# A change to a kernel

A Trainium2 kernel in Tile. Each change is traced through the code before it is run; then its result is given, and at the end why.

## The inputs

From the reference program:

~~~python
D_MODEL = 1024
BATCH = 1
SEQ = 256
DEPTH = 1
CHUNK = 64
Q_BLOCK = 128
N_HEADS = 8
Q_LORA = 256
KV_LORA = 128
QK_NOPE = 64
QK_ROPE = 32
V_HEAD = 64
QK_HEAD = QK_NOPE + QK_ROPE
ROPE_THETA = 10000.0
CONV_WIDTH = 512
CONV_K = 3
N_EXPERTS = 32
TOP_K = 4
D_EXPERT = 1024
SWIGLU_LIMIT = 7.0
SWIGLU_ALPHA = 1.702
MOE_BLOCK = 256
RMS_EPS = 1e-6
IN_SPLITS = (Q_LORA, KV_LORA, QK_ROPE, CONV_WIDTH, CONV_WIDTH, CONV_WIDTH, D_MODEL, D_MODEL)
IN_WIDTH = Q_LORA + KV_LORA + QK_ROPE + 3 * CONV_WIDTH + 2 * D_MODEL
kernel_name = 'hybrid_mla_shortconv_moe_adaln_block'
_drawn_inputs = setup_inputs
def setup_inputs(seed: int = 0) -> dict:
    key = jax.random.key(seed)
    ks = jax.random.split(key, 24)
    f32 = jnp.float32
    L, D = DEPTH, D_MODEL
    def nrm(k, shape, scale):
        return jax.random.normal(k, shape, f32) * scale
    x = jax.random.normal(ks[0], (BATCH, SEQ, D), f32)
    c = jax.random.normal(ks[1], (BATCH, D), f32)
    offsets = jax.random.randint(ks[2], (BATCH, 1), 0, 4096, dtype=jnp.int32)
    positions = offsets + jnp.arange(SEQ, dtype=jnp.int32)[None, :]
    return {
        'x': x,
        'c': c,
        'positions': positions,
        'w_ada': nrm(ks[3], (L, D, 6 * D), 0.5 * D ** -0.5),
        'b_ada': nrm(ks[4], (L, 6 * D), 0.01),
        'norm_mix_g': 1.0 + nrm(ks[5], (L, D), 0.05),
        'w_in': nrm(ks[6], (L, D, IN_WIDTH), D ** -0.5),
        'q_norm_g': 1.0 + nrm(ks[7], (L, Q_LORA), 0.05),
        'w_uq': nrm(ks[8], (L, Q_LORA, N_HEADS * QK_HEAD), Q_LORA ** -0.5),
        'kv_norm_g': 1.0 + nrm(ks[9], (L, KV_LORA), 0.05),
        'w_ukv': nrm(ks[10], (L, KV_LORA, N_HEADS * (QK_NOPE + V_HEAD)), KV_LORA ** -0.5),
        'w_up_attn': nrm(ks[11], (L, N_HEADS * V_HEAD, D), (N_HEADS * V_HEAD) ** -0.5),
        'conv_w': nrm(ks[12], (L, CONV_K, CONV_WIDTH), CONV_K ** -0.5),
        'w_up_conv': nrm(ks[13], (L, CONV_WIDTH, D), CONV_WIDTH ** -0.5),
        'w_o': nrm(ks[14], (L, D, D), D ** -0.5),
        'norm_ffn_g': 1.0 + nrm(ks[15], (L, D), 0.05),
        'router_w': nrm(ks[16], (L, D, N_EXPERTS), D ** -0.5),
        'router_b': nrm(ks[17], (L, N_EXPERTS), 0.01),
        'w_gu': nrm(ks[18], (L, N_EXPERTS, D, 2 * D_EXPERT), D ** -0.5),
        'b_gu': nrm(ks[19], (L, N_EXPERTS, 2 * D_EXPERT), 0.01),
        'w_down': nrm(ks[20], (L, N_EXPERTS, D_EXPERT, D), D_EXPERT ** -0.5),
        'b_down': nrm(ks[21], (L, N_EXPERTS, D), 0.01),
        'norm_final_g': 1.0 + nrm(ks[22], (D,), 0.05),
    }
def setup_inputs(seed=0):
    import zlib
    import numpy as np
    out = dict(_drawn_inputs(seed))
    spreads = {}
    factors = {'b_ada': 2.834,
     'q_norm_g': 8.0,
     'kv_norm_g': 7.693,
     'router_b': 18.072,
     'b_gu': 44.879,
     'b_down': 55.45,
     'norm_ffn_g': 3.156}
    for name, (base, spread) in spreads.items():
        noise = np.random.default_rng([zlib.crc32(name.encode()), seed]).standard_normal(out[name].shape)
        drawn = base * np.exp(spread * noise) if base else spread * noise
        out[name] = __import__('jax').numpy.asarray(drawn.astype(out[name].dtype))
    for name, factor in factors.items():
        out[name] = (out[name] * factor).astype(out[name].dtype)
    return out
~~~

## The kernel

This version passes the check below.

~~~python
import math
from contextlib import ExitStack
import concourse.bass as bass
import concourse.tile as tile
from concourse import mybir
from concourse.masks import make_identity
from concourse._compat import with_exitstack
F32 = mybir.dt.float32
F32R = mybir.dt.float32r
I32 = mybir.dt.int32
AF = mybir.ActivationFunctionType
ALU = mybir.AluOpType
AX = mybir.AxisListType
P = 128
D = 1024
T = 256
NT = 2
NQ = 8
H = 8
DN = 64
DR = 32
DQK = 96
DV = 64
QL = 256
KVL = 128
CW = 512
NE = 32
TOPK = 4
DE = 1024
CAP = 64
WIN = 4000
EPS = 1e-6
LIMIT = 7.0
ALPHA = 1.702
NEG = -1.0e30
MARK = 3.0e38
NSLOT = 20
INV_FREQ = [1.0, 0.5623413324356079, 0.3162277638912201, 0.17782793939113617, 0.10000000149011612,
            0.05623412877321243, 0.03162277862429619, 0.017782794311642647, 0.009999999776482582,
            0.005623413249850273, 0.003162277862429619, 0.0017782794311642647, 0.0010000000474974513,
            0.000562341301701963, 0.0003162277862429619, 0.00017782794020604342]
TWO_PI_1 = 6.28125
TWO_PI_2 = 0.0019350051879882812
TWO_PI_3 = 2 * math.pi - TWO_PI_1 - TWO_PI_2
ROUND = 12582912.0
PI_DN = 3.1415925
def ap_of(a, offset, dims):
    return bass.AP(tensor=a.tensor, offset=a.offset + offset, ap=dims)
@with_exitstack
def block_kernel(ctx, tc, x, c, positions, w_ada, b_ada, norm_mix_g, w_in, q_norm_g, w_uq, kv_norm_g,
                 w_ukv, w_up_attn, conv_w, w_up_conv, w_o, norm_ffn_g, router_w, router_b, w_gu, b_gu,
                 w_down, b_down, norm_final_g, out, dbg=None):
    nc = tc.nc
    V, S, G, TE = nc.vector, nc.scalar, nc.gpsimd, nc.tensor
    load = nc.sync.dma_start
    def show(name, t):
        if dbg is not None and name in dbg:
            nc.gpsimd.dma_start(dbg[name], t)
    keep = ctx.enter_context(tc.tile_pool(name="keep", bufs=1))
    slots = ctx.enter_context(tc.tile_pool(name="slots", bufs=NSLOT))
    mm = ctx.enter_context(tc.tile_pool(name="mm", bufs=4, space=bass.MemoryType.PSUM))
    ctx.enter_context(tc.manual_schedule())
    def slot(shape, name="wslot", dtype=F32):
        t = slots.tile([P, 2048], dtype, name=name, tag="wslot")
        n = 1
        for s in shape:
            n *= s
        t = t[:, :n]
        if len(shape) == 2:
            t = t.rearrange("p (a b) -> p a b", b=shape[1])
        elif len(shape) == 3:
            t = t.rearrange("p (a b c) -> p a b c", b=shape[1], c=shape[2])
        return t
    def mmt():
        return mm.tile([P, 512], F32, name="mm")
    cT = keep.tile([P, 8], F32, name="cT")
    S.dma_start(cT, c.rearrange("o (p j) -> p (o j)", j=8))
    def ada0_chunk(j):
        w = slot([2048])
        load(w, ap_of(w_ada, j * 6 * D, [[8 * 6 * D, P], [1, 2048]]))
        return w
    ada0 = [ada0_chunk(j) for j in range(4)]
    xs = slot([NT, D], "xs")
    load(xs, x.rearrange("o (i p) d -> p (o i) d", p=P))
    ada0 += [ada0_chunk(j) for j in range(4, 8)]
    pvec = keep.tile([32, P], F32, name="pvec")
    G.memset(pvec, 0.0)
    S.dma_start(pvec[0:8], norm_mix_g.rearrange("o (q p) -> (o q) p", p=P))
    S.dma_start(pvec[8:16], norm_ffn_g.rearrange("o (q p) -> (o q) p", p=P))
    S.dma_start(pvec[16:18], q_norm_g.rearrange("o (q p) -> (o q) p", p=P))
    S.dma_start(pvec[18:19], kv_norm_g)
    S.dma_start(pvec[19:31], conv_w.rearrange("o k (q p) -> (o k q) p", p=P))
    pos_i = keep.tile([NT, P], I32, name="pos_i")
    S.dma_start(pos_i, positions.rearrange("o (i p) -> (o i) p", p=P))
    rw = keep.tile([P, NQ, NE], F32, name="rw")
    rb = keep.tile([1, NE], F32, name="rb")
    bg2 = keep.tile([P, 2, 512], F32R, name="bg2")
    id2 = keep.tile([P, CAP], F32R, name="id2")
    ident = keep.tile([P, P], F32, name="ident")
    make_identity(nc, ident)
    ones = keep.tile([P, P], F32, name="ones")
    V.memset(ones, 1.0)
    tri_i = keep.tile([P, P], I32, name="tri_i")
    G.iota(tri_i, pattern=[[1, P]], base=0, channel_multiplier=-1)
    tri = keep.tile([P, P], F32, name="tri")
    V.tensor_scalar(tri, tri_i, 0.0, None, op0=ALU.is_gt)
    iota2 = keep.tile([P, 2, CAP], F32, name="iota2")
    G.iota(iota2, pattern=[[0, 2], [1, CAP]], base=1, channel_multiplier=0,
           allow_small_or_imprecise_dtypes=True)
    invf = keep.tile([P, DR], F32, name="invf")
    for n, f in enumerate(INV_FREQ):
        G.memset(invf[:, n:n + 17:16], f)
    def rsqrt_mean(dst, ss, n):
        width = dst.shape[-1]
        v = keep.tile([P, 8], F32, name="rs_v", bufs=2)[:, :width]
        u = keep.tile([P, 8], F32, name="rs_u", bufs=2)[:, :width]
        V.tensor_scalar(v, ss, 1.0 / n, EPS, op0=ALU.mult, op1=ALU.add)
        V.tensor_scalar(u.bitcast(I32), v.bitcast(I32), 1, None, op0=ALU.arith_shift_right)
        V.tensor_scalar(dst.bitcast(I32), u.bitcast(I32), -1.0, float(0x5f3759df), op0=ALU.mult, op1=ALU.add)
        for _ in range(3):
            V.tensor_mul(u, dst, dst)
            V.scalar_tensor_tensor(u, u, -0.5, v, op0=ALU.mult, op1=ALU.mult)
            V.scalar_tensor_tensor(dst, u, 1.5, dst, op0=ALU.add, op1=ALU.mult)
    a_col = keep.tile([P, 2, NQ], F32, name="a_col")
    sh_col = keep.tile([P, 2, NQ], F32, name="sh_col")
    gfx = keep.tile([P, 512], F32, name="gfx")
    rstd = keep.tile([P, NT], F32, name="rstd")
    wgt = keep.tile([P, NT, NE], F32, name="wgt")
    rk = keep.tile([P, NT, NE], F32, name="rk")
    flag = keep.tile([1, 2], I32, name="flag")
    wT = keep.tile([NE, T], F32, name="wT")
    pcol = keep.tile([P, 32], F32, name="pcol")
    def affine(dst, ps, n, j, k):
        if k % 2 == 0:
            S.activation(dst, ps, AF.Identity, bias=sh_col[:, n, j:j + 1], scale=a_col[:, n, j:j + 1])
        else:
            V.tensor_scalar(dst, ps, a_col[:, n, j:j + 1], sh_col[:, n, j:j + 1], op0=ALU.mult, op1=ALU.add)
    with tc.tile_pool(name="front", bufs=1) as fr, \
            tc.tile_pool(name="tp", bufs=4, space=bass.MemoryType.PSUM) as tpp:
        def tpt():
            return tpp.tile([P, 512], F32, name="tp")
        def ft(name, shape, bufs=1, tag=None, dtype=F32):
            return fr.tile(shape, dtype, name=name, tag=tag or name, bufs=bufs)
        brow = ft("brow", [P, 512], 2, "pT")
        G.memset(brow, 0.0)
        for b in range(4):
            S.dma_start(brow[32 * b:32 * b + 1, :], b_ada[:, b * 512:(b + 1) * 512])
        cact = keep.tile([P, 8], F32, name="cact")
        S.activation(cact, cT, AF.Sigmoid)
        V.tensor_mul(cact, cact, cT)
        pa = mmt()
        def ada0_mm(j):
            for b in range(4):
                TE.matmul(pa[32 * b:32 * b + 32, :], cact[:, j:j + 1].to_broadcast([P, 32]),
                          ada0[j][:, b * 512:(b + 1) * 512], start=(j == 0), stop=(j == 7),
                          skip_group_check=True)
        for j in range(4):
            ada0_mm(j)
        ss = keep.tile([P, NT], F32, name="ss")
        junk = ft("junk", [P, D], 1, "CT")
        for i in range(NT):
            S.activation(junk, xs[:, i, :], AF.Square, accum_out=ss[:, i:i + 1])
        r0 = keep.tile([P, NT], F32, name="r0")
        rsqrt_mean(r0, ss, D)
        xn = slot([NT, D], "xn")
        V.tensor_scalar(xn[:, 0, :], xs[:, 0, :], r0[:, 0:1], None, op0=ALU.mult)
        V.tensor_scalar(xn[:, 1, :], xs[:, 1, :], r0[:, 1:2], None, op0=ALU.mult)
        ppc = mmt()
        TE.transpose(ppc[:, :32], pvec, ident[:32, :32])
        V.tensor_copy(pcol, ppc[:, :32])
        pos_f = keep.tile([NT, P], F32, name="pos_f")
        V.tensor_copy(pos_f, pos_i)
        TE.transpose(ppc[:, 32:34], pos_f, ident[:NT, :NT])
        posc = keep.tile([P, NT], F32, name="posc")
        V.tensor_copy(posc, ppc[:, 32:34])
        gmix, gffn, qg, kvg = pcol[:, 0:8], pcol[:, 8:16], pcol[:, 16:18], pcol[:, 18:19]
        cw = pcol[:, 19:31].rearrange("p (k q) -> p k q", q=4)
        xps = []
        for q2 in range(4):
            p = tpt().rearrange("p (q t) -> p q t", t=T)
            xps.append(p)
            for q in range(2):
                for i in range(NT):
                    TE.transpose(p[:, q, i * P:(i + 1) * P],
                                 xn[:, i, (2 * q2 + q) * P:(2 * q2 + q + 1) * P], ident)
        ang = ft("ang", [P, NT, DR])
        for i in range(NT):
            V.tensor_scalar(ang[:, i, :], invf, posc[:, i:i + 1], None, op0=ALU.mult)
        cos = ft("cos", [P, NT, DR])
        sin = ft("sin", [P, NT, DR])
        for dst, shift in ((sin, 0.0), (cos, 0.25)):
            nr = ft("nr", [P, NT, DR])
            V.tensor_scalar(nr, ang, 1.0 / (2 * math.pi), shift, op0=ALU.mult, op1=ALU.add)
            V.tensor_scalar(nr, nr, ROUND, None, op0=ALU.add)
            V.tensor_scalar(nr, nr, -ROUND, None, op0=ALU.add)
            V.scalar_tensor_tensor(dst, nr, -TWO_PI_1, ang, op0=ALU.mult, op1=ALU.add)
            V.scalar_tensor_tensor(dst, nr, -TWO_PI_2, dst, op0=ALU.mult, op1=ALU.add)
            V.scalar_tensor_tensor(dst, nr, -TWO_PI_3, dst, op0=ALU.mult, op1=ALU.add)
            V.tensor_scalar(dst, dst, shift * 2 * math.pi, PI_DN, op0=ALU.add, op1=ALU.min)
            V.tensor_scalar(dst, dst, -PI_DN, None, op0=ALU.max)
            S.activation(dst, dst, AF.Sin)
        for j in range(4, 8):
            ada0_mm(j)
        arow = ft("arow", [P, 512], 1, "cuT")
        V.tensor_add(arow, brow, pa)
        pc = mmt()
        for q in range(4):
            TE.transpose(pc[:, q * P:(q + 1) * P], arow[:, q * P:(q + 1) * P], ident)
        pcv = pc.rearrange("p (q b r) -> p b q r", b=4, r=32)
        V.tensor_copy(sh_col[:, 0, :].rearrange("p (b q) -> p b q", q=4), pcv[:, 0:2, :, 0])
        V.tensor_scalar(a_col[:, 0, :].rearrange("p (b q) -> p b q", q=4), pcv[:, 2:4, :, 0], 1.0, None, op0=ALU.add)
        V.tensor_mul(a_col[:, 0, :], a_col[:, 0, :], gmix)
        def mul3(o, l, r, start, stop):
            TE.matmul(o, l[0], r[0], start=start, stop=False, skip_group_check=True)
            TE.matmul(o, l[0], r[1], start=False, stop=False, skip_group_check=True)
            TE.matmul(o, l[1], r[0], start=False, stop=stop, skip_group_check=True)
        def cut(pair, *idx):
            return [t[idx] for t in pair]
        lo_on = "GVGVGVGVGV" + "GGGG" + "GGGG" + "GVGV" + "GVGV"
        def split(raw, shape):
            hi = slot(shape, "whi", F32R)
            lo = slot(shape, "wlo", F32R)
            S.activation(hi, raw, AF.Copy)
            eng = V if lo_on[len(done)] == "V" else G
            eng.tensor_tensor(lo, raw, hi, op=ALU.subtract)
            return [hi, lo]
        def win_unit(c0, n, half):
            return [4, n], ap_of(w_in, half * 4 * P * WIN + c0, [[WIN, P], [P * WIN, 4], [1, n]])
        def mat_unit(m, k):
            return [2, D], m.rearrange("o (q p) d -> p (o q) d", p=P)[:, 2 * k:2 * k + 2, :]
        jobs = [win_unit(0, 416, h) for h in range(2)]
        jobs += [win_unit(928, 512, h) for h in range(2)]
        jobs += [win_unit(416, 512, 0), ([2, 768], w_uq.rearrange("o (q p) f -> p (o q) f", p=P)),
                 ([1024], w_ukv.rearrange("o p f -> (o p) f")), win_unit(416, 512, 1)]
        jobs += [win_unit(1440, 512, h) for h in range(2)]
        jobs += [win_unit(1952 + b * 512, 512, h) for b in range(4) for h in range(2)]
        jobs += [mat_unit(m, k) for m in (w_up_attn, w_up_conv) for k in range(2)]
        jobs += [mat_unit(w_o, k) for k in range(4)]
        raws, done, taken = [], [], [0]
        def fetch(n):
            while len(raws) < min(n, len(jobs)):
                shape, src = jobs[len(raws)]
                w = slot(shape)
                load(w, src)
                raws.append((w, shape))
        def ahead(n):
            fetch(n)
            while len(done) < min(n, len(jobs)):
                done.append(split(*raws[len(done)]))
        def unit(look=2, raw=1):
            k = taken[0]
            taken[0] += 1
            ahead(k + 1 + look)
            fetch(k + 1 + look + raw)
            u = done[k]
            done[k] = None
            return u
        ahead(1)
        hT = [slot([NQ, T], "hTh", F32R), slot([NQ, T], "hTl", F32R)]
        h32 = slot([NQ, T], "h32")
        for k in range(4):
            for q, eng in ((k, 1), (k + 4, 0)):
                affine(h32[:, q, :], xps[q // 2][:, q % 2, :], 0, q, eng)
        for half in range(2):
            hs_ = slice(4 * half, 4 * half + 4)
            S.activation(hT[0][:, hs_, :], h32[:, hs_, :], AF.Copy)
            V.tensor_sub(hT[1][:, hs_, :], h32[:, hs_, :], hT[0][:, hs_, :])
        S.dma_start(rw, router_w.rearrange("o (q p) e -> p (o q) e", p=P))
        S.dma_start(rb, router_b)
        ada_acc = {}
        def ada_start(g):
            a = ft("ada_acc", [P, D], 2)
            G.memset(a, 0.0)
            G.dma_start(a[0:1, :], b_ada[:, g * D:(g + 1) * D])
            ada_acc[g] = a
        ada_todo = [(g, jj) for g in (2, 3, 4, 5) for jj in range(4)]
        ada_raw = []
        def ada_fetch(n=1):
            for _ in range(n):
                if ada_todo:
                    g, jj = ada_todo.pop(0)
                    w = slot([2, D])
                    load(w, ap_of(w_ada, g * D + 2 * jj * 6 * D, [[8 * 6 * D, P], [6 * D, 2], [1, D]]))
                    ada_raw.append((g, jj, w))
        def ada_next(n=1, more=1):
            for _ in range(n):
                if ada_raw:
                    g, jj, w = ada_raw.pop(0)
                    if jj == 0:
                        ada_start(g)
                    a = ada_acc[g]
                    for j in range(2):
                        V.scalar_tensor_tensor(a, w[:, j, :], cact[:, 2 * jj + j:2 * jj + j + 1], a,
                                               op0=ALU.mult, op1=ALU.add)
            ada_fetch(more)
        def cols(acc):
            p = tpt()
            for q in range(NQ):
                TE.matmul(p[:, q:q + 1], acc[:, q * P:(q + 1) * P], ones[:, 0:1], start=True, stop=True)
            return p[:, :NQ]
        def rope(dst, src, i, nh):
            a = ft("ra", [P, 4, DR], 2)[:, :nh]
            b = ft("rb", [P, 4, DR], 2)[:, :nh]
            V.tensor_mul(a, src, cos[:, i:i + 1, :].to_broadcast([P, nh, DR]))
            V.tensor_mul(b, src, sin[:, i:i + 1, :].to_broadcast([P, nh, DR]))
            V.tensor_sub(dst[:, :, 0:16], a[:, :, 0:16], b[:, :, 16:32])
            V.tensor_add(dst[:, :, 16:32], b[:, :, 0:16], a[:, :, 16:32])
        def proj(u, ps, half, n):
            for i in range(NT):
                for q in range(4):
                    mul3(ps[i][:, :n], cut(hT, slice(None), 4 * half + q, slice(i * P, (i + 1) * P)),
                         cut(u, slice(None), q), half == 0 and q == 0, half == 1 and q == 3)
        def projT(u, ps, half):
            for m in range(4):
                for q in range(4):
                    mul3(ps[m // 2][:, m % 2, :], cut(u, slice(None), q, slice(m * P, (m + 1) * P)),
                         cut(hT, slice(None), 4 * half + q), half == 0 and q == 0 and m % 2 == 0,
                         half == 1 and q == 3)
        def two():
            return [mmt() for _ in range(2)]
        def twoT():
            return [mmt().rearrange("p (m t) -> p m t", t=T) for _ in range(2)]
        pl = two()
        u = unit()
        ada_fetch(2)
        proj(u, pl, 0, 416)
        proj(unit(), pl, 1, 416)
        qq = slot([NT, H, DQK], "qq")
        kk = slot([NT, H, DQK], "kk")
        vv = slot([NT, H, DV], "vv")
        lat = ft("lat", [P, NT, 384], 1, "cuT")
        junk = ft("junk2", [P, QL], 2, "pe0")
        ls = keep.tile([P, NT, 2], F32, name="ls")
        lr = keep.tile([P, NT, 2], F32, name="lr")
        kr = ft("kr", [P, NT, 1, DR])
        for i in range(NT):
            S.activation(junk[:, :QL], pl[i][:, :QL], AF.Square, accum_out=ls[:, i, 0:1])
            S.activation(junk[:, :KVL], pl[i][:, QL:384], AF.Square, scale=math.sqrt(2.0),
                         accum_out=ls[:, i, 1:2])
        rsqrt_mean(lr.rearrange("p a b -> p (a b)"), ls.rearrange("p a b -> p (a b)"), QL)
        for i in range(NT):
            S.activation(lat[:, i, :QL], pl[i][:, :QL], AF.Copy, scale=lr[:, i, 0:1])
            V.tensor_scalar(lat[:, i, QL:], pl[i][:, QL:384], lr[:, i, 1:2], None, op0=ALU.mult)
            rope(kr[:, i], pl[i][:, 384:416].rearrange("p (h r) -> p h r", h=1), i, 1)
            V.tensor_copy(kk[:, i, :, DN:], kr[:, i].to_broadcast([P, H, DR]))
        ada_next()
        pc_ = twoT()
        projT(unit(), pc_, 0)
        ada_next()
        projT(unit(), pc_, 1)
        ada_next()
        CT = ft("CT", [P, 4, T])
        for m2 in range(2):
            S.activation(CT[:, 2 * m2:2 * m2 + 2, :], pc_[m2], AF.Copy)
        pq = tpt().rearrange("p (q t) -> p q t", t=T)
        pk = tpt()
        for i in range(NT):
            for q in range(2):
                TE.transpose(pq[:, q, i * P:(i + 1) * P], lat[:, i, q * P:(q + 1) * P], ident)
            TE.transpose(pk[:, i * P:(i + 1) * P], lat[:, i, QL:], ident)
        qlT = [ft("qlTh", [P, 2, T], 2, "pe1", F32R), ft("qlTl", [P, 2, T], 2, "pe1", F32R)]
        kvT = [ft("kvTh", [P, T], 2, "pe0", F32R), ft("kvTl", [P, T], 2, "pe0", F32R)]
        for q in range(2):
            S.activation(qlT[0][:, q, :], pq[:, q, :], AF.Copy, scale=qg[:, q:q + 1])
            V.scalar_tensor_tensor(qlT[1][:, q, :], pq[:, q, :], qg[:, q:q + 1], qlT[0][:, q, :],
                                   op0=ALU.mult, op1=ALU.subtract)
        S.activation(kvT[0], pk[:, :T], AF.Copy, scale=kvg)
        V.scalar_tensor_tensor(kvT[1], pk[:, :T], kvg, kvT[0], op0=ALU.mult, op1=ALU.subtract)
        pu = twoT()
        projT(unit(), pu, 0)
        ada_next()
        wuq = unit()
        wukv = unit()
        for i in range(NT):
            ts_ = slice(i * P, (i + 1) * P)
            for hb in range(2):
                p = tpt()
                for q in range(2):
                    mul3(p[:, :384], cut(qlT, slice(None), q, ts_),
                         cut(wuq, slice(None), q, slice(hb * 384, (hb + 1) * 384)), q == 0, q == 1)
                pv = p[:, :384].rearrange("p (h r) -> p h r", r=DQK)
                S.activation(qq[:, i, 4 * hb:4 * hb + 4, :DN], pv[:, :, :DN], AF.Copy)
                rope(qq[:, i, 4 * hb:4 * hb + 4, DN:], pv[:, :, DN:], i, 4)
            for hb in range(2):
                p = tpt()
                mul3(p, cut(kvT, slice(None), ts_), cut(wukv, slice(None), slice(hb * 512, (hb + 1) * 512)),
                     True, True)
                pv = p.rearrange("p (h r) -> p h r", r=P)
                S.activation(kk[:, i, 4 * hb:4 * hb + 4, :DN], pv[:, :, :DN], AF.Copy)
                V.tensor_copy(vv[:, i, 4 * hb:4 * hb + 4, :], pv[:, :, DN:])
        projT(unit(), pu, 1)
        ada_next()
        cuT = ft("cuT", [P, 4, T + 2])
        G.memset(cuT[:, :, 0:2], 0.0)
        for m2 in range(2):
            V.tensor_mul(cuT[:, 2 * m2:2 * m2 + 2, 2:], CT[:, 2 * m2:2 * m2 + 2, :], pu[m2])
        zt = ft("zt", [P, 4, T], tag="CT")
        for m in range(4):
            V.tensor_scalar(zt[:, m, :], cuT[:, m, 2:], cw[:, 2, m:m + 1], None, op0=ALU.mult)
            for k in (1, 0):
                V.scalar_tensor_tensor(zt[:, m, :], cuT[:, m, k:k + T], cw[:, k, m:m + 1], zt[:, m, :],
                                       op0=ALU.mult, op1=ALU.add)
        qT = slot([H, T], "qT")
        kT = slot([H, T], "kT")
        def qkt(hp):
            for src, t in ((qq, qT), (kk, kT)):
                p = tpt().rearrange("p (h t) -> p h t", t=T)
                for h in range(2):
                    for i in range(NT):
                        TE.transpose(p[:DQK, h, i * P:(i + 1) * P], src[:, i, 2 * hp + h, :], ident)
                if src is qq:
                    S.activation(t[:DQK, 2 * hp:2 * hp + 2, :], p[:DQK], AF.Copy)
                else:
                    V.tensor_copy(t[:DQK, 2 * hp:2 * hp + 2, :], p[:DQK])
        scale = DQK ** -0.5
        def scores(hp):
            pr = []
            for i in range(NT):
                nk = (i + 1) * P
                p = tpt()[:, :2 * nk].rearrange("p (h k) -> p h k", k=nk)
                for h in range(2):
                    TE.matmul(p[:, h, :], qT[:DQK, 2 * hp + h, i * P:(i + 1) * P], kT[:DQK, 2 * hp + h, :nk],
                              start=True, stop=True)
                V.memset(p[0:64, :, nk - 64:], NEG)
                mx = keep.tile([P, 2], F32, name="mx", bufs=2)
                sm = keep.tile([P, 2], F32, name="sm", bufs=2)
                V.reduce_max(mx, p, axis=AX.X)
                V.tensor_scalar(mx, mx, -scale, None, op0=ALU.mult)
                pe = ft(f"pe{i}", [P, 2, nk], 2)
                for h in range(2):
                    S.activation(pe[:, h, :], p[:, h, :], AF.Exp, bias=mx[:, h:h + 1], scale=scale,
                                 accum_out=sm[:, h:h + 1])
                V.reciprocal(sm, sm)
                for h in range(2):
                    V.tensor_scalar(pe[:, h, :], pe[:, h, :], sm[:, h:h + 1], None, op0=ALU.mult)
                pr.append(pe)
            return pr
        def pv_t(pr):
            r = []
            for h in range(2):
                p = tpt()
                TE.transpose(p[:, 0:P], pr[0][:, h, :], ident)
                TE.transpose(p[:, P:2 * P], pr[1][:, h, :P], ident)
                TE.transpose(p[:, 2 * P:3 * P], pr[1][:, h, P:], ident)
                pT = ft("pT", [P, 3 * P], 2)
                if h:
                    S.activation(pT, p[:, :3 * P], AF.Copy)
                else:
                    V.tensor_copy(pT, p[:, :3 * P])
                r.append(pT)
            return r
        attn_s = slot([2, 4, T], "attnT", F32R)
        attnT = [attn_s[:, 0], attn_s[:, 1]]
        def pv_m(hp, pTs):
            po = tpt()
            for h in range(2):
                o = po[64 * h:64 * h + 64]
                TE.matmul(o[:, :T], vv[:, 0, 2 * hp + h, :], pTs[h][:, :T], start=True, stop=False,
                          skip_group_check=True)
                TE.matmul(o[:, P:T], vv[:, 1, 2 * hp + h, :], pTs[h][:, T:], start=False, stop=True,
                          skip_group_check=True)
            S.activation(attnT[0][:, hp, :], po[:, :T], AF.Copy)
            V.tensor_sub(attnT[1][:, hp, :], po[:, :T], attnT[0][:, hp, :])
        z_s = slot([2, 4, T], "zT", F32R)
        zT = [z_s[:, 0], z_s[:, 1]]
        sg = [None, None]
        pb = twoT()
        def b_done():
            for m2 in range(2):
                ms = slice(2 * m2, 2 * m2 + 2)
                V.tensor_mul(zt[:, ms, :], zt[:, ms, :], pb[m2])
                S.activation(zT[0][:, ms, :], zt[:, ms, :], AF.Copy)
                G.tensor_sub(zT[1][:, ms, :], zt[:, ms, :], zT[0][:, ms, :])
        gate_ps = {}
        def gate(k):
            b, half = divmod(k, 2)
            if half == 0:
                gate_ps[b] = two()
            if k % 4 == 0:
                sg[k // 4] = slot([NT, D], "sg")
            proj(unit(), gate_ps[b], half, 512)
            if half:
                for i in range(NT):
                    S.activation(sg[b // 2][:, i, (b % 2) * 512:(b % 2 + 1) * 512], gate_ps[b][i], AF.Sigmoid)
            if k >= 4:
                ada_next(2, 2)
        qkt(0)
        qkt(1)
        projT(unit(), pb, 0)
        ada_next()
        pr = scores(0)
        qkt(2)
        qkt(3)
        projT(unit(), pb, 1)
        b_done()
        ada_next()
        for hp in range(4):
            nx = scores(hp + 1) if hp < 3 else None
            pTs = pv_t(pr)
            gate(hp)
            pv_m(hp, pTs)
            pr = nx
            if hp == 1:
                gm_b = ft("gm_b", [P, D], 1, "CT")
                for h in range(2):
                    p = tpt()
                    TE.matmul(p, ones, ada_acc[2][:, h * 512:(h + 1) * 512], start=True, stop=True)
                    S.activation(gm_b[:, h * 512:(h + 1) * 512], p, AF.Copy)
        for k in range(4, 8):
            gate(k)
            if k == 5:
                pcs = cols(ada_acc[3])
                V.tensor_copy(sh_col[:, 1, :], pcs)
        ua = [unit(2), unit(2)]
        uc = [unit(0), unit(0)]
        def branch(i, src, us, s):
            for h in range(2):
                hs = slice(h * 512, (h + 1) * 512)
                p = mmt()
                for q in range(4):
                    mul3(p, cut(src, slice(None), q, slice(i * P, (i + 1) * P)),
                         cut(us[q // 2], slice(None), q % 2, hs), q == 0, q == 3)
                V.tensor_mul(s[:, i, hs], s[:, i, hs], p)
        def merge_t(i):
            for q2 in range(2):
                p = tpt().rearrange("p (q t) -> p q t", t=P)
                for q in range(4):
                    qq_ = 4 * q2 + q
                    TE.transpose(p[:, q, :], sg[0][:, i, qq_ * P:(qq_ + 1) * P], ident)
                ts_ = slice(i * P, (i + 1) * P)
                qs = slice(4 * q2, 4 * q2 + 4)
                S.activation(mT[0][:, qs, ts_], p, AF.Copy)
                V.tensor_sub(mT[1][:, qs, ts_], p, mT[0][:, qs, ts_])
        def merge(i):
            for h in range(2):
                hs = slice(h * 512, (h + 1) * 512)
                V.tensor_add(sg[0][:, i, hs], sg[0][:, i, hs], sg[1][:, i, hs])
        branch(0, attnT, ua, sg[0])
        ada_next()
        branch(0, zT, uc, sg[1])
        merge(0)
        branch(1, attnT, ua, sg[0])
        mT = [slot([NQ, T], "mTh", F32R), slot([NQ, T], "mTl", F32R)]
        merge_t(0)
        wo = [unit(0) for _ in range(2)]
        branch(1, zT, uc, sg[1])
        merge(1)
        wo += [unit(0) for _ in range(2)]
        ss1 = keep.tile([P, NT, 2], F32, name="ss1")
        def wo_mm(i, h):
            p = mmt()
            for q in range(NQ):
                mul3(p, cut(mT, slice(None), q, slice(i * P, (i + 1) * P)),
                     cut(wo[q // 2], slice(None), q % 2, slice(h * 512, (h + 1) * 512)), q == 0, q == NQ - 1)
            return p
        def x1_half(i, h, p):
            hs = slice(h * 512, (h + 1) * 512)
            jk = ft("jk", [P, 512], 2, "pT")
            V.tensor_mul(jk, p, gm_b[:, hs])
            V.tensor_add(xs[:, i, hs], xs[:, i, hs], jk)
            jk = ft("jk", [P, 512], 2, "pT")
            S.activation(jk, xs[:, i, hs], AF.Square, accum_out=ss1[:, i, h:h + 1])
        def x1_t(i, h):
            p = tpt().rearrange("p (q t) -> p q t", t=P)
            for q in range(4):
                TE.transpose(p[:, q, :], xs[:, i, (4 * h + q) * P:(4 * h + q + 1) * P], ident)
            t = ft("x1T", [P, 4, P], 2, "pe1")
            if h:
                V.tensor_copy(t, p)
            else:
                S.activation(t, p, AF.Copy)
            return t
        rwa = ft("rwa", [P, NQ, NE], 2, "pe0")
        cb = ft("cb", [P, NE])
        def bias_table():
            raw = slot([2, 512])
            rows = b_gu.rearrange("o e (q f) -> (o e q) f", f=512)
            for t in range(2):
                for k in range(2):
                    load(raw[64 * k:64 * k + 64, t, :], rows[64 * t:64 * t + 64, :])
            S.activation(bg2, raw, AF.Copy)
            G.tensor_tensor(bg2[64:], raw[64:], bg2[64:], op=ALU.subtract)
            for k in range(2):
                G.tensor_copy(id2[64 * k:64 * k + 64, :], ident[64 * k:64 * k + 64, 64 * k:64 * k + 64])
        lg = ft("lg", [P, NT, NE + 8])
        V.memset(lg[:, :, NE:], NEG)
        m8 = keep.tile([P, NT, 8], F32, name="m8")
        V.memset(m8, NEG)
        t8 = keep.tile([P, NT, 8], F32, name="t8")
        mk = ft("mk", [P, NT, NE + 8])
        msk = ft("msk", [P, NT, NE])
        ex = ft("ex", [P, NT, NE])
        den = keep.tile([P, NT], F32, name="den")
        lps = {}
        def logits(i, h, t):
            if h == 0:
                lps[i] = tpt()
            for q in range(4):
                TE.matmul(lps[i][:, :NE], t[:, q, :], rwa[:, 4 * h + q, :], start=(h == 0 and q == 0),
                          stop=(h == 1 and q == 3))
        def topk(i):
            V.scalar_tensor_tensor(lg[:, i, :NE], lps[i][:, :NE], rstd[:, i:i + 1], cb, op0=ALU.mult, op1=ALU.add)
            V.max(t8[:, i, :], lg[:, i, :NE])
            V.tensor_copy(m8[:, i, :TOPK], t8[:, i, :TOPK])
            V.match_replace(mk[:, i, :], m8[:, i, :], lg[:, i, :], MARK)
            V.tensor_scalar(msk[:, i, :], mk[:, i, :NE], MARK, None, op0=ALU.is_equal)
        def weights(i):
            nm = keep.tile([P, 1], F32, name="nm", bufs=2)
            V.tensor_scalar(nm, t8[:, i, 0:1], -1.0, None, op0=ALU.mult)
            S.activation(ex[:, i, :], lg[:, i, :NE], AF.Exp, bias=nm)
            V.scalar_tensor_tensor(ex[:, i, :], ex[:, i, :], 1.0, msk[:, i, :], op0=ALU.mult, op1=ALU.mult,
                                   accum_out=den[:, i:i + 1])
            V.reciprocal(den[:, i:i + 1], den[:, i:i + 1])
            V.tensor_scalar(wgt[:, i, :], ex[:, i, :], den[:, i:i + 1], None, op0=ALU.mult)
        def norm1(i):
            V.tensor_add(ss[:, i:i + 1], ss1[:, i, 0:1], ss1[:, i, 1:2])
            rsqrt_mean(rstd[:, i:i + 1], ss[:, i:i + 1], D)
        xn1 = [slot([NT, D], "xn1h", F32R), slot([NT, D], "xn1l", F32R)]
        def xn1_split(i):
            S.activation(xn1[0][:, i, :], xs[:, i, :], AF.Copy, scale=rstd[:, i:i + 1])
            V.scalar_tensor_tensor(xn1[1][:, i, :], xs[:, i, :], rstd[:, i:i + 1], xn1[0][:, i, :],
                                   op0=ALU.mult, op1=ALU.subtract)
        acc = [[None, None], [None, None]]
        def acc_start(i, h):
            acc[i][h] = mmt()
            TE.matmul(acc[i][h], ident, xs[:, i, h * 512:(h + 1) * 512], start=True, stop=False,
                      skip_group_check=True)
        p0 = wo_mm(0, 0)
        x1_half(0, 0, p0)
        merge_t(1)
        p1 = wo_mm(0, 1)
        x1_half(0, 1, p1)
        norm1(0)
        pcs = cols(ada_acc[4])
        V.scalar_tensor_tensor(a_col[:, 1, :], pcs, 1.0, gffn, op0=ALU.add, op1=ALU.mult)
        for q in range(NQ):
            G.tensor_scalar(rwa[:, q, :], rw[:, q, :], a_col[:, 1, q:q + 1], None, op0=ALU.mult)
        p = tpt()
        TE.matmul(p[:, :NE], ones[0:1, :], rb, start=True, stop=False)
        for q in range(NQ):
            TE.matmul(p[:, :NE], sh_col[:, 1, q:q + 1].to_broadcast([P, P]), rw[:, q, :], start=False,
                      stop=(q == NQ - 1))
        V.tensor_copy(cb, p[:, :NE])
        p2 = wo_mm(1, 0)
        t00 = x1_t(0, 0)
        t01 = x1_t(0, 1)
        x1_half(1, 0, p2)
        p3 = wo_mm(1, 1)
        x1_half(1, 1, p3)
        xn1_split(0)
        bias_table()
        logits(0, 0, t00)
        logits(0, 1, t01)
        topk(0)
        t10 = x1_t(1, 0)
        acc_start(0, 0)
        acc_start(0, 1)
        t11 = x1_t(1, 1)
        logits(1, 0, t10)
        norm1(1)
        logits(1, 1, t11)
        topk(1)
        prk = tpt().rearrange("p (a e) -> p a e", e=NE)
        TE.matmul(prk[:, 0, :], tri, msk[:, 0, :], start=True, stop=True)
        TE.matmul(prk[:, 1, :], ones, msk[:, 0, :], start=True, stop=False)
        TE.matmul(prk[:, 1, :], tri, msk[:, 1, :], start=False, stop=True)
        V.scalar_tensor_tensor(rk, prk[:, 0:2, :], 1.0, msk, op0=ALU.add, op1=ALU.mult)
        xn1_split(1)
        weights(0)
        weights(1)
        pn = tpt()
        TE.matmul(pn[:, :NE], ones, msk[:, 0, :], start=True, stop=False)
        TE.matmul(pn[:, :NE], ones, msk[:, 1, :], start=False, stop=True)
        cmax = keep.tile([1, 2], F32, name="cmax")
        V.reduce_max(cmax[:, 0:1], pn[0:1, :NE], axis=AX.X)
        V.tensor_copy(flag[:, 0:1], cmax[:, 0:1])
        show("lg", lg[:, :, :NE])
        show("wgt", wgt)
        show("rk", rk)
        show("x1", xs)
        def late_front():
            pw = tpt()
            for i in range(NT):
                TE.transpose(pw[:NE, i * P:(i + 1) * P], wgt[:, i, :], ident)
            V.tensor_copy(wT, pw[:NE, :T])
            p = tpt()
            for h in range(2):
                TE.matmul(p[64 * h:64 * h + 64, :], ones[:, :64], ada_acc[5][:, h * 512:(h + 1) * 512],
                          start=True, stop=True)
            S.activation(gfx, p, AF.Copy)
        late_front()
        acc_start(1, 0)
        acc_start(1, 1)
    mo = ctx.enter_context(tc.tile_pool(name="moe", bufs=2))
    pgu = ctx.enter_context(tc.tile_pool(name="pgu", bufs=1, space=bass.MemoryType.PSUM))
    pmi = ctx.enter_context(tc.tile_pool(name="pmi", bufs=2, space=bass.MemoryType.PSUM))
    def pmt():
        return pmi.tile([P, 512], F32, name="pm")
    def onehot(rks):
        oh = mo.tile([P, NT, 4, CAP], F32R, name="oh", bufs=1)
        for i in range(NT):
            for k in range(4):
                V.tensor_scalar(oh[:, i, k, :], iota2[:, 0, :], rks[k][:, i, :], None, op0=ALU.is_equal)
        return oh
    def gather(rks):
        oh = onehot(rks).rearrange("p i a b -> p i (a b)")
        hs = mo.tile([P, NQ, 4 * CAP], F32, name="hsel", bufs=1)
        for q2 in range(4):
            p = pmt().rearrange("p (q c) -> p q c", c=4 * CAP)
            for q in range(2):
                qs = slice((2 * q2 + q) * P, (2 * q2 + q + 1) * P)
                for i in range(NT):
                    for k in range(2):
                        TE.matmul(p[:, q, :], xn1[k][:, i, qs], oh[:, i, :], start=(i == 0 and k == 0),
                                  stop=(i == NT - 1 and k == 1))
            for q in range(2):
                affine(hs[:, 2 * q2 + q, :], p[:, q, :], 1, 2 * q2 + q, q2)
        return hs
    def spread(rks, ws):
        ow = mo.tile([P, NT, 2, CAP], F32, name="ow")
        p = pmt()
        for i in range(NT):
            for k in range(2):
                V.tensor_scalar(ow[:, i, k, :], iota2[:, 0, :], rks[k][:, i, :], ws[k][:, i, :],
                                op0=ALU.is_equal, op1=ALU.mult)
            TE.transpose(p[:, i * P:(i + 1) * P], ow[:, i].rearrange("p a b -> p (a b)"), ident)
        s2 = mo.tile([P, T], F32, name="s2")
        S.activation(s2, p[:, :T], AF.Copy)
        return s2
    def gate_up(hs, c0, bias, chunk):
        pg = pgu.tile([P, 2, 512], F32, name="pg")
        for n in range(2):
            bias(n, pg[:, n, :])
        for k in range(NQ):
            w = chunk(k)
            for n in range(2):
                for g in range(2):
                    f0 = n * DE + g * 512
                    TE.matmul(pg[64 * g:64 * g + 64, n, :], hs[:, k, c0:c0 + CAP], w[:, f0:f0 + 512],
                              start=False, stop=(k == NQ - 1), skip_group_check=True)
        return pg
    def act(pg):
        ga = mo.tile([P, 512], F32, name="ga", bufs=1)
        sgm = mo.tile([P, 512], F32, name="sgm", bufs=1)
        up = mo.tile([P, 512], F32, name="up", bufs=1)
        V.tensor_scalar(ga, pg[:, 0, :], LIMIT, None, op0=ALU.min)
        S.activation(sgm, ga, AF.Sigmoid, scale=ALPHA)
        V.tensor_scalar(up, pg[:, 1, :], LIMIT, -LIMIT, op0=ALU.min, op1=ALU.max)
        V.scalar_tensor_tensor(up, up, 1.0, ga, op0=ALU.add, op1=ALU.mult)
        V.tensor_mul(up, up, sgm)
        return up
    def down(a, chunk, yp, k2):
        p = pmt().rearrange("p (q c) -> p q c", c=P)
        for q in range(4):
            TE.transpose(p[:, q, :], a[:, q * P:(q + 1) * P], ident)
        aT = mo.tile([P, 4, P], F32, name="aT", bufs=1)
        V.tensor_copy(aT, p)
        py = pmt()
        for k in range(4):
            w = chunk(k)
            for q in range(2):
                g, qa = divmod(2 * k + q, 4)
                for h in range(2):
                    TE.matmul(py[64 * h:64 * h + 64, :], aT[:, qa, 64 * g:64 * g + 64],
                              w[:, q, h * 512:(h + 1) * 512], start=(k == 0 and q == 0),
                              stop=(k == 3 and q == 1), skip_group_check=True)
        for h in range(2):
            hp = slice(64 * h, 64 * h + 64)
            V.tensor_mul(yp[64 * k2:64 * k2 + 64, h * 512:(h + 1) * 512], gfx[hp, :], py[hp, :])
    def scatter(s2, yp, n=P):
        for i in range(NT):
            for h in range(2):
                TE.matmul(acc[i][h], s2[:n, i * P:(i + 1) * P], yp[:n, h * 512:(h + 1) * 512],
                          start=False, stop=False, skip_group_check=True)
    gu_v = w_gu.rearrange("o e (q p) f -> p (o e) q f", p=P)
    dn_v = w_down.rearrange("o e (k q p) d -> p (o e) k q d", q=2, p=P)
    def gu_chunk(e, q):
        w = slot([2048])
        load(w, gu_v[:, e, q, :])
        return w
    def dn_chunk(e, k):
        w = slot([2, D])
        load(w, dn_v[:, e, k])
        return w
    def ecol(t, e):
        return t[:, :, e:e + 1]
    bdn = mo.tile([NE, D], F32, name="bdn", tag="gfin", bufs=1)
    G.dma_start(bdn, b_down.rearrange("o e d -> (o e) d"))
    def quad(e):
        return gather([ecol(rk, e + k) for k in range(4)])
    def beyond():
        cur = keep.tile([P, 1], F32, name="cur")
        lane = keep.tile([P, NE], F32, name="lane")
        V.memset(cur, 0.0)
        G.iota(lane, pattern=[[1, NE]], base=0, channel_multiplier=0, allow_small_or_imprecise_dtypes=True)
        at = keep.tile([P, NE], F32, name="at")
        pick = keep.tile([P, NE], F32, name="pick")
        we = keep.tile([P, NT, 1], F32, name="we")
        re = keep.tile([P, 5, NT, 1], F32, name="re")
        reg = nc.values_load(flag[0:1, 0:1], min_val=0, max_val=T)
        with tc.If(reg > CAP):
            with tc.For_i(0, NE, 1) as e:
                row = slot([2, 2, 512], "row")
                load(row[0:1], b_gu[:, bass.ds(e, 1), :].rearrange("o a (n g f) -> (o a) n g f", n=2, f=512))
                wg = []
                for q in range(NQ):
                    w = slot([2048])
                    load(w, w_gu[:, bass.ds(e, 1)].rearrange("o a (q p) f -> p (o a q) f", p=P)[:, q, :])
                    wg.append(w)
                wd = []
                for k in range(4):
                    w = slot([2, D])
                    load(w, w_down[:, bass.ds(e, 1)].rearrange("o a (k p) d -> p (o a k) d", p=P)[:, 2 * k:2 * k + 2, :])
                    wd.append(w)
                V.tensor_scalar(at, lane, cur, None, op0=ALU.is_equal)
                V.tensor_scalar(cur, cur, 1.0, None, op0=ALU.add)
                for i in range(NT):
                    V.scalar_tensor_tensor(pick, at, 1.0, rk[:, i, :], op0=ALU.mult, op1=ALU.mult,
                                           accum_out=re[:, 0, i, :])
                    V.scalar_tensor_tensor(pick, at, 1.0, wgt[:, i, :], op0=ALU.mult, op1=ALU.mult,
                                           accum_out=we[:, i, :])
                for b in range(1, 5):
                    V.tensor_scalar(re[:, b], re[:, 0], -float(b * CAP), None, op0=ALU.add)
                rks = [re[:, b] for b in range(1, 5)]
                hb = gather(rks)
                def bias_row(n, o):
                    for g in range(2):
                        TE.matmul(o[64 * g:64 * g + 64, :], ones[0:1, :64], row[0:1, n, g, :], start=True,
                                  stop=False, skip_group_check=True)
                for b in range(3):
                    if b % 2 == 0:
                        s2 = spread(rks[b:b + 2], [we, we])
                        yp = mo.tile([P, D], F32, name="yp", bufs=1)
                    a = act(gate_up(hb, CAP * b, bias_row, lambda q: wg[q]))
                    down(a, lambda k: wd[k], yp, b % 2)
                    if b == 1:
                        scatter(s2, yp)
                scatter(s2, yp, CAP)
    hs = quad(0)
    pend = None
    for e in range(NE):
        sel = mo.tile([P, 4, CAP], F32R, name="sel")
        r0 = 4 * (e % 16)
        G.tensor_copy(sel, id2[:, r0:r0 + 4][:, :, None].to_broadcast([P, 4, CAP]))
        def bias(n, o):
            TE.matmul(o, sel[:, 2 * n:2 * n + 2, :].rearrange("p g c -> p (g c)"), bg2[:, e // 16, :],
                      start=True, stop=False, skip_group_check=True)
        pg = gate_up(hs, CAP * (e % 4), bias, lambda q: gu_chunk(e, q))
        if e == 0:
            for h in range(2):
                p = pmt()
                TE.matmul(p[:NE, :], ones[64 * h:64 * h + 1, :NE], gfx[64 * h:64 * h + 1, :], start=True, stop=True)
                V.tensor_mul(bdn[:, h * 512:(h + 1) * 512], bdn[:, h * 512:(h + 1) * 512], p[:NE, :])
            for i in range(NT):
                for h in range(2):
                    TE.matmul(acc[i][h], wT[:, i * P:(i + 1) * P], bdn[:, h * 512:(h + 1) * 512],
                              start=False, stop=False, skip_group_check=True)
        if e == 2:
            gfin_b = mo.tile([P, D], F32, name="gfin_b", tag="gfin", bufs=1)
            G.dma_start(gfin_b[0:1, :], norm_final_g.rearrange("(o d) -> o d", o=1))
            for h in range(2):
                p = pmt()
                TE.matmul(p, ones[0:1, :], gfin_b[0:1, h * 512:(h + 1) * 512], start=True, stop=True)
                S.activation(gfin_b[:, h * 512:(h + 1) * 512], p, AF.Copy)
        a = act(pg)
        if e % 2 == 0:
            if pend is not None:
                scatter(*pend)
            s2 = spread([ecol(rk, e), ecol(rk, e + 1)], [ecol(wgt, e), ecol(wgt, e + 1)])
            yp = mo.tile([P, D], F32, name="yp", bufs=1)
        if e % 4 == 3 and e != 3 and e + 1 < NE:
            hs = quad(e + 1)
        down(a, lambda k: dn_chunk(e, k), yp, e % 2)
        if e % 2:
            pend = (s2, yp)
        if e == 3:
            scatter(*pend)
            pend = None
            beyond()
            hs = quad(e + 1)
    scatter(*pend)
    ssf = keep.tile([P, NT, 2], F32, name="ssf")
    rf = keep.tile([P, NT], F32, name="rf")
    for i in range(NT):
        for h in range(2):
            sq = mo.tile([P, 512], F32, name="sgm", bufs=1)
            S.activation(sq, acc[i][h], AF.Square, accum_out=ssf[:, i, h:h + 1])
    for i in range(NT):
        V.tensor_add(ss[:, i:i + 1], ssf[:, i, 0:1], ssf[:, i, 1:2])
        rsqrt_mean(rf[:, i:i + 1], ss[:, i:i + 1], D)
        o = slot([D], "o")
        for h in range(2):
            hsl = slice(h * 512, (h + 1) * 512)
            V.scalar_tensor_tensor(o[:, hsl], acc[i][h], rf[:, i:i + 1], gfin_b[:, hsl],
                                   op0=ALU.mult, op1=ALU.mult)
        load(out.rearrange("o (i p) d -> p (o i) d", p=P)[:, i, :], o)
_INS = ['x', 'c', 'positions', 'w_ada', 'b_ada', 'norm_mix_g', 'w_in', 'q_norm_g', 'w_uq', 'kv_norm_g',
        'w_ukv', 'w_up_attn', 'conv_w', 'w_up_conv', 'w_o', 'norm_ffn_g', 'router_w', 'router_b', 'w_gu',
        'b_gu', 'w_down', 'b_down', 'norm_final_g']
def kernel(**inputs):
    import numpy as np
    import concourse.bacc as bacc
    from concourse.bass_utils import run_bass_kernel_spmd
    nc = bacc.Bacc("TRN2", target_bir_lowering=False, num_devices=1)
    arrays, args = {}, []
    for name in _INS:
        a = np.ascontiguousarray(inputs[name])
        arrays[f"in_{name}"] = a
        args.append(nc.dram_tensor(f"in_{name}", a.shape, mybir.dt.from_np(a.dtype), kind="ExternalInput").ap())
    out = nc.dram_tensor("out_0", (1, T, D), F32, kind="ExternalOutput").ap()
    with tile.TileContext(nc) as tc:
        block_kernel(tc, *args, out)
    r = run_bass_kernel_spmd(nc, [arrays], core_ids=[0])
    return r.results[0]["out_0"]
~~~

## The check

Each version is built for the chip and then run in the instruction-level simulator with its race detector on. The run must end, and the outputs must be finite and agree with the reference within bounds. A version can fail by a data race, a semaphore race, a deadlock, NaN or inf, wrong values, a read of memory that it has not written, or a refusal by the build. The simulator fills memory that was never written with NaN and refuses most reads of bytes that still belong to an earlier tile. Tile gives a tile its slot at its first write; tiles of one tag take their slots in the order in which the code first writes them, while other ready work may be reordered; a deadlock over slots is found when the kernel is built. The race detector takes semaphore waits and drains, with what follows from them, as order. Queue order serves between TensorE's matmuls and transposes, except in the row-tile case below; on another engine it does not order a compute instruction's write after an earlier compute instruction's read, whatever the distance. It also counts as data races, when nothing orders them, two engines on one PSUM bank and 32-partition quadrant, reads included; two matmuls from different row tiles of one tiling mode into one bank and quadrant; and two Pool instructions in which different Q7 cores both read or both write the same 16 partitions, the cores being counted from each operand's start partition. A wait on an engine's compute instruction covers its earlier compute instructions. Most reads of SBUF or PSUM bytes last written under another tensor's name are refused, padding included.

## Change 1, to the kernel above

~~~diff
--- before.py
+++ after.py
@@ -774,14 +774,21 @@
                           start=False, stop=False, skip_group_check=True)
     gu_v = w_gu.rearrange("o e (q p) f -> p (o e) q f", p=P)
     dn_v = w_down.rearrange("o e (k q p) d -> p (o e) k q d", q=2, p=P)
-    def gu_chunk(e, q):
-        w = slot([2048])
-        load(w, gu_v[:, e, q, :])
-        return w
-    def dn_chunk(e, k):
-        w = slot([2, D])
-        load(w, dn_v[:, e, k])
-        return w
+    gone, here = [0], []
+    def prefetch(n):
+        while len(here) < n and gone[0] < 12 * NE:
+            e, k = divmod(gone[0], 12)
+            gone[0] += 1
+            if k < NQ:
+                w = slot([2048])
+                load(w, gu_v[:, e, k, :])
+            else:
+                w = slot([2, D])
+                load(w, dn_v[:, e, k - NQ])
+            here.append(w)
+    def chunk(k):
+        prefetch(1)
+        return here.pop(0)
     def ecol(t, e):
         return t[:, :, e:e + 1]
     bdn = mo.tile([NE, D], F32, name="bdn", tag="gfin", bufs=1)
@@ -797,21 +804,21 @@
         pick = keep.tile([P, NE], F32, name="pick")
         we = keep.tile([P, NT, 1], F32, name="we")
         re = keep.tile([P, 5, NT, 1], F32, name="re")
+        row = slot([2, 2, 512], "row")
+        ring = [slot([2, D], "ring") for _ in range(4)]
         reg = nc.values_load(flag[0:1, 0:1], min_val=0, max_val=T)
         with tc.If(reg > CAP):
             with tc.For_i(0, NE, 1) as e:
-                row = slot([2, 2, 512], "row")
                 load(row[0:1], b_gu[:, bass.ds(e, 1), :].rearrange("o a (n g f) -> (o a) n g f", n=2, f=512))
-                wg = []
-                for q in range(NQ):
-                    w = slot([2048])
-                    load(w, w_gu[:, bass.ds(e, 1)].rearrange("o a (q p) f -> p (o a q) f", p=P)[:, q, :])
-                    wg.append(w)
-                wd = []
-                for k in range(4):
-                    w = slot([2, D])
-                    load(w, w_down[:, bass.ds(e, 1)].rearrange("o a (k p) d -> p (o a k) d", p=P)[:, 2 * k:2 * k + 2, :])
-                    wd.append(w)
+                gu_e = w_gu[:, bass.ds(e, 1)].rearrange("o a (q p) f -> p (o a q) f", p=P)
+                dn_e = w_down[:, bass.ds(e, 1)].rearrange("o a (k p) d -> p (o a k) d", p=P)
+                def gu_in(q):
+                    w = ring[q % 4].rearrange("p a b -> p (a b)")
+                    load(w, gu_e[:, q, :])
+                    return w
+                def dn_in(k):
+                    load(ring[k], dn_e[:, 2 * k:2 * k + 2, :])
+                    return ring[k]
                 V.tensor_scalar(at, lane, cur, None, op0=ALU.is_equal)
                 V.tensor_scalar(cur, cur, 1.0, None, op0=ALU.add)
                 for i in range(NT):
@@ -831,8 +838,8 @@
                     if b % 2 == 0:
                         s2 = spread(rks[b:b + 2], [we, we])
                         yp = mo.tile([P, D], F32, name="yp", bufs=1)
-                    a = act(gate_up(hb, CAP * b, bias_row, lambda q: wg[q]))
-                    down(a, lambda k: wd[k], yp, b % 2)
+                    a = act(gate_up(hb, CAP * b, bias_row, gu_in))
+                    down(a, dn_in, yp, b % 2)
                     if b == 1:
                         scatter(s2, yp)
                 scatter(s2, yp, CAP)
@@ -845,7 +852,7 @@
         def bias(n, o):
             TE.matmul(o, sel[:, 2 * n:2 * n + 2, :].rearrange("p g c -> p (g c)"), bg2[:, e // 16, :],
                       start=True, stop=False, skip_group_check=True)
-        pg = gate_up(hs, CAP * (e % 4), bias, lambda q: gu_chunk(e, q))
+        pg = gate_up(hs, CAP * (e % 4), bias, chunk)
         if e == 0:
             for h in range(2):
                 p = pmt()
@@ -870,12 +877,13 @@
             yp = mo.tile([P, D], F32, name="yp", bufs=1)
         if e % 4 == 3 and e != 3 and e + 1 < NE:
             hs = quad(e + 1)
-        down(a, lambda k: dn_chunk(e, k), yp, e % 2)
+        down(a, chunk, yp, e % 2)
         if e % 2:
             pend = (s2, yp)
         if e == 3:
             scatter(*pend)
             pend = None
+            prefetch(NSLOT - 7)
             beyond()
             hs = quad(e + 1)
     scatter(*pend)
~~~

### Trace

1. The diff, hunk by hunk.
 - `gu_chunk`/`dn_chunk` become `prefetch(n)`, the list `here`, the counter `gone` and `chunk(k)`. These touch pool `slots`, tag `wslot`, 20 slots.
 - In `beyond`, `row` and four `ring` tiles are made before the `If`. The 12 per-iteration weight tiles become `gu_in(q)` (ring index `q % 4`) and `dn_in(k)` (ring index `k`).
 - `gate_up` and `down` inside the loop take `gu_in` and `dn_in`.
 - `gate_up` and `down` in the main loop take `chunk`.
 - At `e == 3`, `prefetch(NSLOT - 7)` loads 13 tiles before `beyond()`.
 - No PSUM bank, hand-made semaphore or pool changes.

2. Does the FIFO hand each caller the right weights? At e=0, `chunk(0)` calls `prefetch(1)` with `here` empty. `divmod(0, 12)` gives (0, 0), so `gu_v[:, 0, 0, :]` is loaded and popped.
 - `gate_up` makes 8 calls, k=0..7. `down` then makes 4, with `gone` 8..11 and `dn_v[:, 0, 0..3]`.
 - Four experts use 4*12 = 48 entries. `prefetch(13)` follows `down` of e=3, so it starts at (4, 0) and covers all 12 units of expert 4 plus (5, 0).
 - At e=4, `gate_up` pops (4, 0..7) and `down` pops (4, 8..11). At e=5, `chunk(0)` finds one entry and pops (5, 0); `chunk(1)` finds none and loads (5, 1).
 - The last is `gone[0]` = 383, giving (31, 11), k - NQ = 3. The list is never empty at a pop.
 `quad` between the two calls takes no chunk. The order closes.

3. Shapes and names. Units k<8 are `[P, 2048]`, read as `w[:, f0:f0 + 512]` with f0 at most 1536. Units k>=8 are `[P, 2, 1024]`, read as `w[:, q, ...]`. The local `e` in `prefetch` does not touch the outer `e` that `bias` closes over. The parameter `chunk` of `gate_up` hides the new function harmlessly.

4. Slots: does 13 + 5 fit? The tiles of tag `wslot` that are still to be read at e=3 must be listed.
 - `xn1[0]` and `xn1[1]` are read by every later `gather`: 2 slots.
 - `xs` is last read by `acc_start(1, 1)` and `xn1_split(1)`, before the MoE. `show` does nothing with `dbg=None`.
 - `sg`, `mT`, `wo`, the raw `w_ada` tiles, and the raw tile of `bias_table` are read only in the front.
 - `hs`, `yp`, `s2`, `bdn`, `gfin_b` live in `mo`, not here.
 - Prefetched tiles: 13. `row` and `ring`: 5.
 The sum is 2 + 13 + 5 = 20 = NSLOT. The count is exact, with nothing to spare.

5. Is a cycle possible with zero spare? The 13 loads come first in code and need slots of e=2 and e=3 chunks. Those are freed by TensorE matmuls that precede `prefetch` in code and wait for nothing issued later.
 - `row` and the ring get slots at first write, inside the loop. The five slots left over belong to older chunks, whose last readers are also matmuls of e<=3.
 - No tile of the tag is first written between them and the end of the loop, so nothing in `beyond` needs slot 21.
 - The next new tile is (5, 1). By then expert 4's 12 tiles and (5, 0) have been read, in order, by matmuls that wait for none of the later loads.
 No cycle is found. Retention of old Python references does not hold slots: `raws` keeps 26 raw tiles (2 + 2 + 4 + 2 + 8 + 4 + 4) while the pool has 20.

6. Ring views. `slot([2, D])` is `[P, 2, 1024]`; `rearrange("p a b -> p (a b)")` merges adjacent dims to `[P, 2048]`, matching `gu_e[:, q, :]`. `dn_in` fills `ring[k]`, `[P, 2, 1024]`, from `dn_e[:, 2 * k:2 * k + 2, :]`. Both source patterns are those of the removed loads, with `bass.ds(e, 1)` on the expert. Partition dim stays dim 0, and all operands are F32 as before.

7. Ring reuse in one iteration, b=0. q=0 loads ring[0], and four matmuls (n, g) read it; q=1..3 use ring[1..3].
 - q=4 loads ring[0] again. The write comes after the four q=0 reads in code, on the same tile. Is it ordered? The load is from SP and the readers are on TensorE; Tile records a WAR on the tile and makes SP wait. The matmul that follows waits for the new load (RAW).
 - q=7 uses ring[3]. Then `dn_in(0)` overwrites ring[0], last read by q=4's matmuls; `dn_in(3)` overwrites ring[3], last read by q=7's.
 - b=1: `gu_in(0)` overwrites ring[0] after `down`'s k=0 matmuls. b=2 is the same.
 Each load returns its tile straight into the matmuls, so no reader is coded after the overwrite of its data. With the removed `wg`, weights were reloaded once per expert; here they are reloaded for each b, with the same bytes.
 DMA after DMA into one ring tile always has matmuls between, and the second load waits on these. The Trainium skill's DMA page says a queue does not order two DMAs; the order here comes from completion waits, not the queue.

8. Across iterations. The first `row` and `ring[0]` writes of trip e+1 follow reads by trip e's matmuls. The default back edge of `tc.For_i` drains and crosses all-engine barriers, so these writes cannot start early.
 Does a tile made outside and first written inside lose its bytes at trip 2? Every trip writes `row[0:1]` before `bias_row` reads it, and each ring tile before its matmuls. Only partition 0 of `row` is read (`row[0:1, n, g, :]`). No never-written byte and no byte under another name is read.

9. DMAs in flight over the control flow. The 13 prefetch loads start before `values_load` and the `If`, and their readers stand after it. Could a loop's semaphore reset lose their completions?
 Tile generates every semaphore here, and the loop edge drains and meets barriers before resets. The printed lines add no manual wait or clear. How the builder carries an outside DMA's tick past an `If` is not in the code, so no fault can be shown; some risk remains.
 If the `If` is not taken, the prefetched tiles still have their loads ahead of the reads.

10. Are prefetched bytes disturbed by the loop? They hold 13 slots until expert 4 and 5's matmuls, and `xn1` holds 2 until the last `quad`. The loop writes only its own 5 slots and the `mo`/`keep` tiles that it wrote before. Values are unchanged: the same weights multiply in the same order, n, g and k as before.

11. Weighing. The FIFO order (step 2), the exact slot sum (steps 4 and 5) and ring hazards (step 7) all close. The riskiest new access is the load into `ring[q % 4]` at q=4, closed by Tile's WAR wait on that tile's matmuls; next is the zero-spare pool, closed by 2 + 13 + 5 = 20. The remaining doubt is the loads in flight across the `If`. The forecast is a pass.

Verdict before the run: it passes the check (chance of passing: 82 in 100).

### Result

The version passed the check.

## Why change 1 passed

A near version deadlocked:

~~~text
DeadlockException: Deadlock detected!
Tile row_2502 (needed by I-2489, BassTileConditionalBlock from kernel.py::808) is waiting for a slot of tag 'wslot' of pool 'slots' (bufs=20); only 15 of that tag's slots are held (by wslot_2441, wslot_2443, wslot_2445, wslot_2447, wslot_2449, wslot_2451, wslot_2453, wslot_2455, wslot_2457, wslot_2459, wslot_2461, wslot_2463, wslot_2465, xn1h_1643, xn1l_1644), but this control-flow block can't start until as many are free as its body uses.
If the tiles on a line above must be live at the same time, raise bufs= for their tag or give some of them another tag.
  line 919, in kernel: with tile.TileContext(nc) as tc:
~~~

From that version to this one:

~~~diff
--- before.py
+++ after.py
@@ -805,19 +805,19 @@
         we = keep.tile([P, NT, 1], F32, name="we")
         re = keep.tile([P, 5, NT, 1], F32, name="re")
+        row = slot([2, 2, 512], "row")
+        ring = [slot([2, D], "ring") for _ in range(4)]
         reg = nc.values_load(flag[0:1, 0:1], min_val=0, max_val=T)
         with tc.If(reg > CAP):
             with tc.For_i(0, NE, 1) as e:
-                row = slot([2, 2, 512], "row")
                 load(row[0:1], b_gu[:, bass.ds(e, 1), :].rearrange("o a (n g f) -> (o a) n g f", n=2, f=512))
                 gu_e = w_gu[:, bass.ds(e, 1)].rearrange("o a (q p) f -> p (o a q) f", p=P)
                 dn_e = w_down[:, bass.ds(e, 1)].rearrange("o a (k p) d -> p (o a k) d", p=P)
                 def gu_in(q):
-                    w = slot([2048])
+                    w = ring[q % 4].rearrange("p a b -> p (a b)")
                     load(w, gu_e[:, q, :])
                     return w
                 def dn_in(k):
-                    w = slot([2, D])
-                    load(w, dn_e[:, 2 * k:2 * k + 2, :])
-                    return w
+                    load(ring[k], dn_e[:, 2 * k:2 * k + 2, :])
+                    return ring[k]
                 V.tensor_scalar(at, lane, cur, None, op0=ALU.is_equal)
                 V.tensor_scalar(cur, cur, 1.0, None, op0=ALU.add)
~~~

Slots of tag `wslot` are where it could most easily have broken. `prefetch(NSLOT - 7)` holds 13 tiles across `beyond()`, and `xn1` holds 2 until the last `quad`, so 15 of 20 are taken and 5 are free. The deciding rule comes from the message: a control-flow block "can't start until as many are free as its body uses". The prefetched tiles are read only after the block, by experts 4 and 5, so waiting frees none of them.

This version makes `row` and `ring = [slot([2, D], "ring") for _ in range(4)]` once, and every load in the body writes one of these five tiles, through `row[0:1]`, `ring[q % 4]` or `ring[k]`. Beside `xn1`, the body uses 5 slots, and 15 + 5 = 20.

The near version called `slot` inside `gu_in` and `dn_in`: 1 `row`, then 8 + 4 tiles for each of three `b`, 37 calls. Its message lists exactly 13 `wslot` tiles, `xn1h_1643` and `xn1l_1644` as held, and names `row_2502` as the tile waiting. How many slots it counts for the body is not printed; more than 5 follows.

In the kernel before the change the body used 1 + 8 + 4 = 13 beside `xn1`, but nothing was prefetched, so 18 could be free. Reuse of the ring is ordered by Tile's waits on the tile's matmuls.

On a chip. No chip run of this version is shown, and a pass in the simulator leaves that open.

The trace in hindsight. Steps 4 and 5 decided it: 2 + 13 + 5 = 20, which the message confirms with its 15 held slots. Step 5 reached the right count without the stronger rule that this block needs all 5 of its body's slots beside `xn1` free before it starts.

Step 10 is false in "The loop writes only its own 5 slots and the `mo`/`keep` tiles": it also writes PSUM, in `pg`, the `pmt()` tiles and `acc` through `scatter`. None of these holds prefetched bytes, so its conclusion stands.

Step 9 left open how the builder carries a load's completion past an `If`; the pass settles that for the simulator only, and only for the branch that its inputs took; whether the `If` was taken is not printed.

To carry over. When loads are prefetched across a Tile control-flow block, add the slots held over it to all that the block's body uses of the same tag beside the tiles already held, and compare the sum with `bufs`; tiles made once and reused keep the body's share small.
